# A change to a kernel

A Trainium2 kernel in Tile for eight cores. Each change is traced through the code before it is run; then its result is given, and at the end why.

## The inputs

From the reference program:

~~~python
D_MODEL = 1024
BATCH = 1
SEQ = 512
DEPTH = 2
HEAD_DIM = 64
ROPE_THETA = 10000.0
NORM_EPS = 1e-6
NEG = -1e30
BRANCH_W = D_MODEL // 2
N_BRANCH = 4
NSA_HEADS = BRANCH_W // HEAD_DIM
NSA_KV = 2
NSA_R = NSA_HEADS // NSA_KV
CMP_LEN = 32
CMP_STRIDE = 16
CMP_HIDDEN = 256
SEL_LEN = 64
SEL_TOPK = 16
NSA_WINDOW = 512
SEL_Q_CHUNK = 32
FORCE_BONUS = 1e3
SWA_HEADS = BRANCH_W // HEAD_DIM
SWA_KV = 2
SWA_R = SWA_HEADS // SWA_KV
SWA_WINDOW = 128
Q_BLOCK = 128
CONV_CH = BRANCH_W
CONV_WIDTH = 31
POOL_CH = BRANCH_W
POOL_WINDOWS = (2, 4, 8, 16)
POOL_GROUPS = 4
POOL_GROUP_CH = POOL_CH // POOL_GROUPS
D_FF = ((8 * D_MODEL // 3) + 127) // 128 * 128
FFN_CONV_WIDTH = 3
IN_SIZES = (
    NSA_HEADS * HEAD_DIM,
    3 * 2 * NSA_KV * HEAD_DIM,
    3 * NSA_HEADS,
    SWA_HEADS * HEAD_DIM,
    2 * SWA_KV * HEAD_DIM,
    2 * CONV_CH,
    POOL_CH,
)
IN_COLS = sum(IN_SIZES)
kernel_name = "hybrid_nsa_conformer_pool_swa_block"
_drawn_inputs = setup_float32
def setup_float32(seed: int = 0) -> dict:
    key = jax.random.key(0)
    ks = jax.random.split(key, 24)
    f32 = jnp.float32
    L = DEPTH
    def nrm(k, shape, scale):
        return jax.random.normal(k, shape, f32) * scale
    return {
        "x": nrm(ks[0], (BATCH, SEQ, D_MODEL), 1.0),
        "norm_mix_pre": 1.0 + nrm(ks[1], (L, D_MODEL), 0.05),
        "norm_mix_post": 1.0 + nrm(ks[2], (L, D_MODEL), 0.05),
        "norm_ffn_pre": 1.0 + nrm(ks[3], (L, D_MODEL), 0.05),
        "norm_ffn_post": 1.0 + nrm(ks[4], (L, D_MODEL), 0.05),
        "w_in": nrm(ks[5], (L, D_MODEL, IN_COLS), D_MODEL ** -0.5),
        "nsa_cmp_pos": nrm(ks[6], (L, 2, CMP_LEN, HEAD_DIM), 0.1),
        "nsa_cmp_w1": nrm(ks[7], (L, 2, CMP_LEN * HEAD_DIM, CMP_HIDDEN), (CMP_LEN * HEAD_DIM) ** -0.5),
        "nsa_cmp_w2": nrm(ks[8], (L, 2, CMP_HIDDEN, HEAD_DIM), CMP_HIDDEN ** -0.5),
        "swa_sinks": nrm(ks[9], (L, SWA_HEADS), 0.5),
        "conv_w": nrm(ks[10], (L, CONV_WIDTH, CONV_CH), CONV_WIDTH ** -0.5),
        "conv_b": nrm(ks[11], (L, CONV_CH), 0.01),
        "conv_ln_g": 1.0 + nrm(ks[12], (L, CONV_CH), 0.05),
        "conv_ln_b": nrm(ks[13], (L, CONV_CH), 0.01),
        "pool_w": nrm(ks[14], (L, POOL_GROUPS, POOL_GROUP_CH, POOL_GROUP_CH), POOL_GROUP_CH ** -0.5),
        "pool_scale": 1.0 + nrm(ks[15], (L, POOL_CH), 0.1),
        "w_branch": nrm(ks[16], (L, N_BRANCH, BRANCH_W, D_MODEL), BRANCH_W ** -0.5),
        "w_gate": nrm(ks[17], (L, D_MODEL, N_BRANCH * D_MODEL), D_MODEL ** -0.5),
        "w_o": nrm(ks[18], (L, D_MODEL, D_MODEL), D_MODEL ** -0.5),
        "ffn_w_up": nrm(ks[19], (L, D_MODEL, 2 * D_FF), D_MODEL ** -0.5),
        "ffn_conv_w": nrm(ks[20], (L, FFN_CONV_WIDTH, 2 * D_FF), FFN_CONV_WIDTH ** -0.5),
        "ffn_conv_b": nrm(ks[21], (L, 2 * D_FF), 0.01),
        "ffn_w_down": nrm(ks[22], (L, D_FF, D_MODEL), D_FF ** -0.5),
    }
def setup_float32(seed=0):
    import zlib
    import numpy as np
    out = dict(_drawn_inputs(seed))
    spreads = {}
    factors = {'swa_sinks': 7.055, 'conv_b': 4.637, 'conv_ln_b': 8.0, 'ffn_conv_b': 4.932}
    for name, (base, spread) in spreads.items():
        noise = np.random.default_rng([zlib.crc32(name.encode()), seed]).standard_normal(out[name].shape)
        drawn = base * np.exp(spread * noise) if base else spread * noise
        out[name] = jnp.asarray(drawn.astype(out[name].dtype))
    for name, factor in factors.items():
        out[name] = (out[name] * factor).astype(out[name].dtype)
    return out
def setup_inputs():
    return {k: jnp.asarray(v).astype(jnp.bfloat16) for k, v in setup_float32(0).items()}
~~~

## The kernel

This version passes the check below. Parts that the changes do not touch are left out, as marked.

~~~python
from contextlib import ExitStack
import numpy as np
import ml_dtypes
from concourse import mybir
import concourse.bass as bass
BF = mybir.dt.bfloat16
F32 = mybir.dt.float32
I32 = mybir.dt.int32
AF = mybir.ActivationFunctionType
ALU = mybir.AluOpType
AX = mybir.AxisListType
G8 = [list(range(8))]
# ... lines 13 to 31 left out
def _tables():
# ... lines 33 to 37 left out
    C = np.concatenate([C64, C64], 0)
    S = np.concatenate([S64, S64], 0)
    rope = np.stack([C * 0.125, C, S * 0.125, S], 1)
    ident = np.eye(128)
# ... lines 42 to 51 left out
    ca = np.concatenate([ident, ones], 1)
# ... lines 53 to 72 left out
    for h in range(8):
        gsel[h, :, [h, 8 + h, 16 + h]] = 0.5
# ... lines 75 to 81 stand in the diff
        self.tags = {}
        self.last = 0.0
    def op(self, eng, outs, ins, cost, lat=100.0):
        t = self.clk[eng]
        for a in ins:
            t = max(t, self.ready.get(a.name, 0.0))
        for a in outs:
# ... lines 89 to 100 stand in the diff
class PlannedEngine:
    def __init__(self, eng, key, plan):
        self._eng, self._key, self._plan = eng, key, plan
    def __getattr__(self, name):
# ... lines 105 to 107 left out
        key, plan = self._key, self._plan
        def call(*args, **kw):
            outs = [kw[k] for k in ("out", "accum_out") if kw.get(k) is not None]
            rest = [a for a in args if isinstance(a, bass.AP)]
            if "out" not in kw and rest:
                outs.append(rest.pop(0))
            ins = rest + [v for k, v in kw.items() if isinstance(v, bass.AP) and k not in ("out", "accum_out")]
            n = outs[0].free_size()
            if name == "tensor_reduce" or name == "reduce_sum" or name == "reduce_max":
                n = ins[0].free_size()
            if name == "dma_start":
# ... lines 119 to 125 stand in the diff
                psum = any(a.space == bass.MemoryType.PSUM for a in outs[:1] + ins)
                wide = psum or any(a.dtype == F32 and a.free_size() > 4 for a in outs[:1] + ins)
# ... lines 128 to 133 left out
                plan.op(key, outs, ins, c if key == "DVE" else 2 * c)
            return fn(*args, **kw)
        return call
class Planned:
    def __init__(self, nc, plan):
        self._nc = nc
        self.vector = PlannedEngine(nc.vector, "DVE", plan)
        self.scalar = PlannedEngine(nc.scalar, "ACT", plan)
        self.gpsimd = PlannedEngine(nc.gpsimd, "POOL", plan)
        self.sync = PlannedEngine(nc.sync, "DMA", plan)
    def __getattr__(self, name):
        return getattr(self._nc, name)
def kernel(tc, ins, outs):
    real_nc = tc.nc
    plan = Plan()
# ... lines 149 to 160 left out
    with es:
        cst = es.enter_context(tc.sbuf_pool(name="cst", bufs=1))
        wp = es.enter_context(tc.sbuf_pool(name="wp", bufs=1))
        ap = es.enter_context(tc.sbuf_pool(name="ap", bufs=1))
        hp = es.enter_context(tc.sbuf_pool(name="hp", bufs=2))
        tp = es.enter_context(tc.sbuf_pool(name="tp", bufs=2))
        pp = es.enter_context(tc.psum_pool(name="pp", bufs=1))
        def ps_mm(shape=(128, 256), dt=F32):
            t = pp.tile(list(shape), dt, name="mm", tag="mm", bufs=7)
# ... lines 170 to 182 left out
        W = {}
        held = {}
        def wtile(shape, dt, name, tag=None):
            tag = tag or name
            t = wp.tile(shape, dt, name=name, tag=tag)
            plan.reuse(t, held.get(tag))
            held[tag] = t
            return t
        xf = wtile([128, 4, 1024], BF, name="xf", tag="wu")
        nc.sync.dma_start(out=xf[:, 0:2], in_=ins["x"][0, 0:256, :].rearrange("(i p) d -> p i d", p=128))
        xr = wtile([32, 2, 1024], BF, name="xr", tag="wd")
        ca = cst.tile([128, 256], BF, name="ca")
        nc.sync.dma_start(out=ca[:], in_=ca_d[:, :])
        ident = ca[:, 0:128]
        ones = ca[:, 128:256]
# ... lines 198 to 203 stand in the diff
            g64 = (sp_pid // 4) * 64
# ... lines 205 to 257 stand in the diff
        perm = cb[:, 0:128]
        mdiag = cb[:, 128:256]
        mprev = cb[:, 256:384]
        iddup = cb[:, 384:448]
        prow = cst.tile([16, 2, 128], BF, name="prow")
        nc.gpsimd.dma_start(out=prow[:], in_=ins["nsa_cmp_pos"].rearrange("l o (i a) d -> i (l o) (a d)", a=2))
        nc.gpsimd.dma_start(out=crow[0:31, :, 1], in_=ins["conv_w"].rearrange("l r c -> r l c"))
        nc.gpsimd.dma_start(out=crow[0:30, :, 0], in_=ins["conv_w"][:, 1:31].rearrange("l r c -> r l c"))
        for j, nm in enumerate(("conv_b", "conv_ln_g", "conv_ln_b", "pool_scale")):
            nc.gpsimd.dma_start(out=crow[31 + j:32 + j], in_=ins[nm][:, :].unsqueeze(0).unsqueeze(2).to_broadcast([1, 2, 2, 64]))
        nc.gpsimd.dma_start(out=cb[:], in_=cb_d[:, :])
        rope = cst.tile([128, 4, 512], BF, name="rope")
        nc.gpsimd.dma_start(out=rope[:], in_=rope_d[:, :, :])
        idf = cst.tile([128, 128], F32, name="idf")
        nc.gpsimd.dma_start(out=idf[:], in_=idf_d[:, :])
        cmask = cst.tile([128, 2, 4, 32], F32, name="cmask")
        nc.gpsimd.dma_start(out=cmask[:], in_=cm_d[:, :].rearrange("p (a i n) -> p a i n", a=2, i=4))
        band = cst.tile([128, 3, 128], BF, name="band")
        nc.gpsimd.dma_start(out=band[:], in_=pool_d[:, :].rearrange("(g p) (a t) -> p g a t", p=128, a=3)[:, bass.ds(ac_pid // 2, 1)].squeeze(1))
        gsel = cst.tile([128, 24], F32, name="gsel")
        nc.gpsimd.dma_start(out=gsel[:], in_=gsel_d[:, :].rearrange("(h p) c -> p h c", p=128)[:, bass.ds(ac_pid, 1)].squeeze(1))
        sink = cst.tile([128, 2], BF, name="sink")
# ... lines 280 to 291 left out
        def gvec(kind, l):
            return gn[:, :, 2 * kind + l].unsqueeze(2).to_broadcast([128, 8, 32])
        def newton(v, n, name):
# ... lines 295 to 297 left out
            for _ in range(2):
# ... lines 299 to 303 left out
        def mm(out, lhsT, rhs, start, stop, share=1, **kw):
            n = rhs.free_size() * (4 if rhs.dtype == F32 else 1)
            plan.op("PE", [out], [lhsT, rhs], max(27.0, n / 1.95 / share), 150.0)
            nc.tensor.matmul(out, lhsT=lhsT, rhs=rhs, start=start, stop=stop, **kw)
        def tr(out, in_, idn):
            n = in_.shape[0] * (4 if in_.dtype == F32 else 1)
            plan.op("PE", [out], [in_, idn], max(27.0, n / 1.95), 150.0)
            nc.tensor.transpose(out, in_, idn)
        def sig(name):
# ... lines 313 to 320 stand in the diff
        def run():
            while threads:
                best = None
                now = plan.clk["PE"]
# ... lines 325 to 333 left out
                t = best[1]
# ... lines 335 to 341 stand in the diff
                    y = next(t[3])
                except StopIteration:
                    threads.remove(t)
                    y = None
# ... lines 346 to 352 stand in the diff
                c_.remote_dma_broadcast_einops(dst, src, remote_sem=recv, **kw)
                c_.wait_inc(recv, 16, acquire=[dst])
            t = max(plan.ready.get(src.name, 0.0) + 1000.0, plan.clk["DMA"]) + dst.nbytes() / 360.0
            plan.clk["DMA"] = t
            plan.ready[dst.name] = t + 900.0
            plan.last = max(plan.last, t + 900.0)
# ... lines 359 to 366 left out
        def norm_send(kind, l, h, name, ev):
            x = xT[h]
# ... lines 369 to 371 left out
            nc.vector.tensor_tensor(xg[:], x[:], gvec(kind, l), ALU.mult)
            yield DEP
# ... lines 374 to 380 stand in the diff
        def resid(ps, kind, l, h, eps):
# ... lines 382 to 384 left out
            nc.vector.tensor_tensor(mg[:], ps[:], gvec(kind, l), ALU.mult)
            yield DEP
# ... lines 387 to 389 left out
            nc.vector.tensor_tensor(xT[h][:], xT[h][:], mr[:], ALU.add)
            yield DEP
        hall = {}
        xT = [cst.tile([128, 8, 32], F32, name=f"xT{h}") for h in range(2)]
        sqj = wtile([128, 2, 1024], BF, name="sqj", tag="wb")
        xn = wtile([128, 4, 1024], BF, name="xn", tag="wo")
        def norm_all(h):
# ... lines 397 to 400 left out
            rs = newton(ss, 2, "rs")
# ... lines 402 to 408 stand in the diff
                    tr(px[:, k], xn[:, 2 * h + i, k * 128:(k + 1) * 128], ident)
                nc.vector.tensor_tensor(hl[:].rearrange("p k r t -> p k (r t)")[:, :, i * 128:(i + 1) * 128], px[:],
                                        gn[:, :, 0].unsqueeze(2).to_broadcast([128, 8, 128]), ALU.mult)
                yield NOW
            hall["hall", 0, h] = hl
            sig(f"hall0{h}")
        def load_x():
            yield "c00"
            for h in range(2):
                px = ps_mm([128, 8, 32], BF)
                for k in range(8):
# ... lines 420 to 427 stand in the diff
        lnp = cst.tile([128, 2, 2], F32, name="lnp")
        snk = cst.tile([128, 2, 2], F32, name="snk")
        def consts():
            pc2 = ps_sm([128, 2, 16], BF)
            for l in range(2):
                nc.tensor.transpose(pc2[:, l], prow[:, l], ident[0:16, 0:16])
            nc.vector.tensor_copy(ppos[:], pc2[:])
            pc = ps_sm([128, 2, 36], BF)
            for l in range(2):
                nc.tensor.transpose(pc[:, l, 0:35], crow[:, l].rearrange("r a c -> r (a c)"), ident[0:35, 0:35])
# ... lines 438 to 441 left out
            diag1(0)
        blk2 = cst.tile([128, 2], BF, name="blk2")
# ... lines 444 to 446 left out
        cc = cst.tile([128, 544], BF, name="cc")
        nc.gpsimd.memset(cc[:], 0.0)
        ub = cst.tile([128, 6, 514], BF, name="ub")
# ... lines 450 to 465 left out
        def diag1(l):
            cdiag = wtile([128, 16, 64], BF, name="cdiag", tag="cdiag")
            nc.vector.scalar_tensor_tensor(
                cdiag[:], iddup.unsqueeze(1).to_broadcast([128, 16, 64]), 0.5,
                cpar[:, l, 0:32:2].unsqueeze(2).to_broadcast([128, 16, 64]), ALU.mult, ALU.mult)
            W[l, "cdiag"] = cdiag
        def diag2(l):
            fdiag = wtile([128, 6, 3, 128], BF, name="fdiag", tag="fdiag")
            for t in range(6):
                sz = 128 if t < 4 else 96
                for j in range(3):
                    nc.gpsimd.tensor_scalar(fdiag[0:sz, t, j, 0:sz], ident[0:sz, 0:sz], fpar[0:sz, t, l, j:j + 1], None, ALU.mult)
            W[l, "fdiag"] = fdiag
        def flat(t, k):
            return t[:, k].rearrange("p r t -> p (r t)")
        def M(l, h):
# ... lines 482 to 484 left out
            Wt, w1 = W[l, "W"], W[l, "w1"]
# ... lines 486 to 576 left out
        def C(l, h):
# ... lines 578 to 581 left out
            w2, xal, qs = W[l, "w2"], W[l, h, "xal"], W[l, h, "qs"]
            nc.vector.tensor_copy(hsel[:, :, 16 * h:16 * h + 16], xal[:, bass.ds(dv_g * 4, 4), 4:12].bitcast(BF))
            sig(f"hs{l}{h}")
            yield DEP
            pk = ps_mm([128, 2, 64])
            for ht in range(2):
                mm(pk[0:64, 0, 0:32], w2[:, 0, ht], hsel[:, ht], ht == 0, ht == 1)
            for ht in range(2):
                mm(pk[0:32, 1, :], hsel[:, 2 + ht], w2[:, 1, ht], ht == 0, ht == 1)
            nc.vector.tensor_scalar(kcT[0:64, h], pk[0:64, 0, 0:32], 0.5, None, ALU.mult)
            nc.vector.tensor_scalar(vc[0:32, h], pk[0:32, 1, :], 0.5, None, ALU.mult)
            yield DEP
# ... lines 594 to 600 left out
            nc.vector.tensor_tensor(scm[:], scm[:], cmx[:].unsqueeze(2).to_broadcast([128, 2, 32]), ALU.subtract)
# ... lines 602 to 608 stand in the diff
            yield DEP
            ptc = ps_mm([32, 2, 128], BF)
            for i in range(2):
                tr(ptc[:, i], pcb[:, i], ident)
            nc.vector.tensor_copy(pcT[0:32, h], ptc[:])
            W[l, h, "cmp"] = csum
            sig(f"cmp{l}{h}")
        def A(l, h):
# ... lines 617 to 619 left out
            Wt = W[l, "W"]
            hh = hall["hall", l, h]
# ... lines 622 to 624 left out
            for j in range(2):
                for k in range(8):
                    mm(pqk[:, j], Wt[:, k, j * 128:(j + 1) * 128], flat(hh, k), k == 0, k == 7)
                yield NOW
# ... lines 629 to 632 left out
            W[l, h, "qs"] = qs
            sig(f"q{l}{h}")
            def rope_in(src, n, ti):
                t1 = tp.tile([128, n, 256], BF, name=f"t1{n}")
                nc.vector.tensor_tensor(t1[:], src, rope[:, ti:ti + n, ts], ALU.mult)
                t2 = tp.tile([128, n, 256], BF, name=f"t2{n}")
                nc.vector.tensor_tensor(t2[:], src, rope[:, 2 + ti:2 + ti + n, ts], ALU.mult)
                return t1, t2
            def rope_mm(t1, t2, n):
                pr_ = ps_mm([128, n, 256])
                mm(pr_[:], ident, t1[:], True, False)
                mm(pr_[:], perm, t2[:], False, True)
# ... lines 645 to 651 stand in the diff
                for k in range(8):
                    mm(pt[:], flat(hh, k)[:, i2 * 128:(i2 + 1) * 128], Wt[:, k, 512:856], k == 0, k == 7)
                nc.scalar.activation(vtok[:, i], pt[:, 0:320], AF.Copy)
                nc.scalar.activation(gat[:, i2], pt[:, 320:344], AF.Tanh, scale=0.5)
                yield NOW
                if i2 == 0:
                    pr_ = rope_mm(*rk, 1)
                    nc.scalar.activation(kwr[:, ts], pr_[:, 0], AF.Copy)
                    pr_ = rope_mm(*rq, 2)
# ... lines 661 to 667 stand in the diff
            yield DEP
            st = {}
            def scores(i2):
# ... lines 671 to 679 stand in the diff
                    mm(S[:, 0:n], qr[:, qi], kk[:, 0:n], True, False)
                    mm(S[:, i * 128:n], ident, mdiag, False, True)
                    if h:
                        nc.vector.tensor_reduce(nm[:, b:b + 1], S[:, 0:n], axis=AX.X, op=ALU.max, negate=True)
                        nc.scalar.activation(P[:, b, 0:n], S[:, 0:n], AF.Exp, bias=nm[:, b:b + 1], accum_out=sm[:, b:b + 1])
                if h == 0:
                    nc.vector.tensor_reduce(nm[:], S2[:, :, 0:n], axis=AX.X, op=ALU.max, negate=True)
                    for b in range(2):
                        nc.scalar.activation(P[:, b, 0:n], S2[:, b, 0:n], AF.Exp, bias=nm[:, b:b + 1], accum_out=sm[:, b:b + 1])
                nd = 1 if i == 0 else 2
                j0 = i + 1 - nd
                Sd = ps_mm([128, 2, 128])
                mm(Sd[:, 0:nd], qr[:, qi], kdr[:, j0 * 128:n], True, False)
# ... lines 693 to 704 stand in the diff
            def transposes(i2):
                i, nd, j0, sm, P, Pd = st[i2]
                PT = ps_mm([128, 2, 4, 128], BF)
# ... lines 708 to 719 stand in the diff
            def values(i2):
                csum = W[l, h, "cmp"]
                i, nd, j0, sm, P, Pd, PTs, PTds = st[i2]
                o = ps_mm([128, 4, 64])
                for b in range(2):
                    for j in range(i + 1):
                        mm(o[:, b], PTs[:, b, j], vtok[:, j, b * 64:(b + 1) * 64], j == 0, j == i)
                for j in range(nd):
# ... lines 728 to 738 stand in the diff
                os_ = st[i2, "os"]
                py = ps_mm([64, 2, 128])
                for b in range(3):
                    mm(py[:, 0], os_[:, b], ident, b == 0, b == 2)
                mm(py[:, 1], os_[:, 3], ident, True, True)
                nc.scalar.activation(yad[:, :, i2 * 128:(i2 + 1) * 128], py[:], AF.Copy)
            scores(0)
            yield NOW
# ... lines 747 to 752 left out
                if i:
                    mm(oo, vtok[:, i - 1, 192:320], band[:, 2], False, True)
# ... lines 755 to 760 stand in the diff
            W[l, h, "ybc"] = ybc
            sig(f"pool{l}{h}")
            yield DEP
            transposes(0)
            yield DEP
# ... lines 766 to 768 left out
            yield DEP
            values(1)
            outs_t(0)
            yield DEP
            outs_t(1)
            ad = hp.tile([128, 4, 2, 256], BF, name="ball_ad")
            bcast(ad[:].rearrange("p k n f -> p k (n f)"), yad[:].rearrange("p n f -> p (n f)"), h, repeat="R (p k) f -> S (R p) k f", sizes={"k": 4})
            W[l, h, "ad"] = ad
# ... lines 777 to 782 stand in the diff
            for n2 in ((2, 1), (0, 3)):
                pgt = ps_mm([128, 2, 256])
                for j, n in enumerate(n2):
                    for k in range(8):
                        mm(pgt[:, j], wg[:, k, n], flat(hh, k), k == 0, k == 7)
                    yield NOW
                s0 = 0 if n2[0] == 2 else 2
                nc.scalar.activation(thg[:, s0:s0 + 2], pgt[:], AF.Tanh, scale=0.5)
            W[l, h, "thg"] = thg
            sig(f"thg{l}{h}")
# ... lines 793 to 798 stand in the diff
            pr = []
            for g2, (ns, ev) in enumerate((((2, 1), "bc"), ((0, 3), "ad"))):
                yield f"{ev}{l}{h}"
                ball = W[l, h, ev]
                pu = ps_mm([128, 2, 256])
                for j, n in enumerate(ns):
                    sl = (1 - j) if ev == "bc" else j
                    for k in range(4):
                        mm(pu[:, j], wb[:, n, k], ball[:, k, sl], k == 0, k == 3)
# ... lines 808 to 814 left out
            mloc = hp.tile([128, 8, 32], BF, name="mloc")
            bcast(mloc[:], m2[:].rearrange("p (s f) -> p s f", s=8), h, rearrange="R p S f -> S p R f")
            yield DEP
            wo = W[l, "wo"]
            pmix = ps_mm([128, 8, 32])
# ... lines 820 to 830 stand in the diff
            def up(t):
                sz = 128 if t < 2 else 96
                pu = ps_mm([128, 2, 256])
                for gv in range(2):
                    for k in range(8):
                        mm(pu[0:sz, gv], wu[:, k, gv, t * 128:t * 128 + sz], flat(hh, k), k == 0, k == 7)
                    if gv == 0:
                        yield NOW
# ... lines 839 to 843 left out
            def cv(t):
                sz = 128 if t < 2 else 96
                pv = ps_mm([128, 2, 256])
                for gv in range(2):
                    for j in range(3):
                        mm(pv[0:sz, gv], fdiag[0:sz, 2 * t + gv, j, 0:sz], ub[0:sz, 2 * t + gv, t0 + j:t0 + j + 256], j == 0, j == 2)
                bias = fpar[0:sz, 2 * t, l, 3:4]
                gb = tp.tile([128, 256], BF, name="gb")
                nc.scalar.activation(gb[0:sz], pv[0:sz, 0], AF.Identity, bias=bias)
                g2 = tp.tile([128, 256], BF, name="g2")
                nc.scalar.activation(g2[0:sz], pv[0:sz, 0], AF.Square, bias=bias)
                nc.vector.tensor_scalar(g2[0:sz], g2[0:sz], GA * GB, GA, ALU.mult, ALU.add)
                nc.vector.tensor_tensor(g2[0:sz], g2[0:sz], gb[0:sz], ALU.mult)
                gt = tp.tile([128, 256], BF, name="gt")
                nc.scalar.activation(gt[0:sz], g2[0:sz], AF.Tanh)
                fv = tp.tile([128, 256], BF, name="fv")
                nc.vector.scalar_tensor_tensor(fv[0:sz], pv[0:sz, 1], fpar[0:sz, 2 * t + 1, l, 3:4], gb[0:sz], ALU.add, ALU.mult)
                f = tp.tile([128, 256], BF, name=f"f{t}")
                nc.vector.scalar_tensor_tensor(f[0:sz], gt[0:sz], 1.0, fv[0:sz], ALU.add, ALU.mult)
                fs.append(f)
# ... lines 864 to 877 stand in the diff
                pd = ps_mm([128, 2, 256])
                for j in range(2):
                    for t in range(3):
                        sz = 128 if t < 2 else 96
                        mm(pd[:, j], wd[0:sz, t, (2 * m + j) * 128:(2 * m + j + 1) * 128], fs[t][0:sz], t == 0, t == 2)
# ... lines 883 to 887 left out
                if m < 3:
                    yield NOW
            rloc = hp.tile([128, 8, 256], BF, name="rloc", tag="rloc")
            bcast(rloc[:], part[:].rearrange("p s m f -> p s (m f)"), h, rearrange="R p S f -> S p R f")
            sig(f"fd{l}{h}")
            yield DEP
            pdn = ps_mm([128, 8, 32])
            for r_ in range(8):
                mm(pdn[:].rearrange("p m t -> p (m t)"), ident, rloc[:, r_], r_ == 0, r_ == 7)
            yield from resid(pdn, 3, l, h, 4 * EPS)
            if l == 0:
                yield from norm_send(0, 1, h, "hall", f"hall1{h}")
            else:
                pxo = ps_mm([128, 2, 128])
                for q in range(4):
                    for k in range(2):
                        tr(pxo[q * 32:(q + 1) * 32, k], xT[h][:, 2 * q + k], idf[:])
                xo = tp.tile([128, 256], BF, name="xo")
                nc.vector.tensor_copy(xo[:], pxo[:].rearrange("p k t -> p (k t)"))
                xall = hp.tile([128, 8, 256], BF, name="xall", tag="rloc")
                bcast(xall[:], xo[:], h, repeat="R p f -> S p R f")
                for q in range(4):
                    nc.sync.dma_start(out=outs[0][0, h * 256:(h + 1) * 256].rearrange("(r t) d -> t r d", t=32)[:, :, q * 256:(q + 1) * 256], in_=xall[q * 32:(q + 1) * 32])
        def params():
            yield "c00"
            pf = ps_mm([128, 6, 2, 4], BF)
            for gv in range(2):
                for t in range(3):
                    sz = 128 if t < 2 else 96
                    for l in range(2):
                        tr(pf[0:sz, 2 * t + gv, l], frow[:, l, gv, t * 128:t * 128 + sz], ident[0:4, 0:4])
            for t in range(6):
                sz = 128 if t < 4 else 96
# ... lines 921 to 949 stand in the diff
~~~

## The check

Each version is built for the chip and then run in the instruction-level simulator with its race detector on. The run must end, and the outputs must be finite and agree with the reference within bounds. A version can fail by a data race, a semaphore race, a deadlock, NaN or inf, wrong values, a read of memory that it has not written, or a refusal by the build. The simulator fills memory that was never written with NaN and refuses most reads of bytes that still belong to an earlier tile. Tile gives a tile its slot at its first write; tiles of one tag take their slots in the order in which the code first writes them, while other ready work may be reordered; a deadlock over slots is found when the kernel is built.

## Change 1, to the kernel above

~~~diff
--- before.py
+++ after.py
@@ -75,7 +75,8 @@
     return rope, ca, cb, cm, pool.reshape(512, 384), gsel.reshape(1024, 24)
 class Plan:
     def __init__(self):
-        self.clk = {"PE": 0.0, "ACT": 0.0, "DVE": 0.0, "POOL": 0.0, "DMA": 0.0}
+        self.busy = 0.0
+        self.clk = {"PE": 0.0, "ACT": 0.0, "DVE": 0.0, "POOL": 0.0, "DMA": 0.0, "SP": 0.0}
         self.ready = {}
         self.used = {}
         self.slots = []
@@ -89,12 +90,27 @@
             t = max(t, self.tags.get(a.name, 0.0))
         f = t + cost
         self.clk[eng] = f
+        if eng == "PE":
+            self.busy += cost
         for a in list(ins) + list(outs):
             self.used[a.name] = max(self.used.get(a.name, 0.0), f + lat)
         for a in outs:
             self.ready[a.name] = max(self.ready.get(a.name, 0.0), f + lat)
         if eng != "PE":
             self.last = max(self.last, f + lat)
+    def dma(self, outs, ins, cost):
+        t = self.clk["SP"]
+        for a in ins:
+            t = max(t, self.ready.get(a.name, 0.0))
+        for a in outs:
+            t = max(t, self.tags.get(a.name, 0.0))
+        self.clk["SP"] = t + 100.0
+        f = max(t + 500.0, self.clk["DMA"]) + cost
+        self.clk["DMA"] = f
+        for a in outs:
+            self.ready[a.name] = max(self.ready.get(a.name, 0.0), f + 1400.0)
+        for a in ins:
+            self.used[a.name] = max(self.used.get(a.name, 0.0), f + 1400.0)
     def reuse(self, new, old):
         if old is not None:
             self.tags[new.name] = self.used.get(old.name, 0.0)
@@ -119,7 +135,7 @@
                 bytes_ = outs[0].nbytes()
                 if ins[0].shape[-1] * 2 < 512:
                     bytes_ *= 2
-                plan.op("DMA", outs, ins, bytes_ / 360.0, 1900.0)
+                plan.dma(outs, ins, bytes_ / 360.0)
             elif key == "ACT":
                 plan.op("ACT", outs, ins, 60.0 + 0.83 * n)
             else:
@@ -198,6 +214,14 @@
         nrows = wtile([8, 1024], BF, name="nrows", tag="cdiag")
         for i, nm in enumerate(("norm_mix_pre", "norm_mix_post", "norm_ffn_pre", "norm_ffn_post")):
             nc.sync.dma_start(out=nrows[2 * i:2 * i + 2, :], in_=ins[nm][:, :])
+        LOAD = 2
+        tick = cst.tile([1, 128], BF, name="tick")
+        tock = cst.tile([1, 128], BF, name="tock")
+        ticks = iter(range(128))
+        def gate():
+            i = next(ticks)
+            nc.vector.memset(tick[:, i:i + 1], 0.0)
+            nc.sync.dma_start(out=tock[:, i:i + 1], in_=tick[:, i:i + 1])
         def load_w1(l):
             w_in = ins["w_in"][l].rearrange("(k p) c -> p k c", p=128)
             Wt = wtile([128, 8, 856], BF, name="W")
@@ -205,53 +229,77 @@
             b128 = (sp_pid // 2) * 128 - (sp_pid // 4) * 256
             def ld(dst, n, off):
                 nc.sync.dma_start(out=Wt[:, :, dst:dst + n], in_=w_in[:, :, off if isinstance(off, slice) else bass.ds(off, n)])
+            W[l, "W"] = Wt
             ld(384, 64, b128 + g64 + 512)
             ld(448, 64, sp_pid * 64 + 2584)
+            yield LOAD
             ld(320, 64, sp_pid * 64 + 2072)
             ld(256, 64, g64 + 1024)
+            yield LOAD
             if l == 0:
                 nc.sync.dma_start(out=xf[:, 2:4], in_=ins["x"][0, 256:512, :].rearrange("(i p) d -> p i d", p=128))
             w1 = wtile([128, 16, 128], BF, name="w1")
-            nc.sync.dma_start(out=w1[:], in_=ins["nsa_cmp_w1"][l, 0].rearrange("(i p) h -> p i h", p=128))
+            W[l, "w1"] = w1
+            w1s = ins["nsa_cmp_w1"][l, 0].rearrange("(i p) h -> p i h", p=128)
+            for j in range(2):
+                nc.sync.dma_start(out=w1[:, 8 * j:8 * j + 8], in_=w1s[:, 8 * j:8 * j + 8])
+                yield LOAD
             ld(0, 64, sp_pid * 64)
             ld(64, 64, sp_pid * 64 + 1304)
+            yield LOAD
             ld(128, 64, g64 + 768)
             ld(192, 64, g64 + 1816)
+            yield LOAD
             w2 = wtile([128, 2, 2, 64], BF, name="w2")
+            W[l, "w2"] = w2
             ld(512, 64, g64 + 896)
             ld(576, 64, g64 + 1152)
+            yield LOAD
             ld(640, 64, g64 + 1944)
             ld(704, 128, (sp_pid // 2) * 128 + 3096)
+            yield LOAD
             ld(832, 24, slice(1280, 1304))
             nc.sync.dma_start(out=w2[:].rearrange("p v t d -> p (v t) d"), in_=ins["nsa_cmp_w2"][l].rearrange("v (t p) d -> p (v t) d", p=128))
             if l == 0:
                 for h in range(2):
                     nc.sync.dma_start(out=xr[:, h], in_=ins["x"][0, bass.ds(sp_pid * 32 + h * 256, 32), :])
-            W[l, "W"], W[l, "w1"], W[l, "w2"] = Wt, w1, w2
         def load_w2(l):
             wg = wtile([128, 8, 4, 128], BF, name="wg")
             src = ins["w_gate"][l].rearrange("(k p) (n d) -> p k n d", p=128, n=4)
+            W[l, "wg"] = wg
             for k in range(8):
                 nc.sync.dma_start(out=wg[:, k], in_=src[:, k, :, bass.ds(sp_pid * 128, 128)])
-            W[l, "wg"] = wg
-        def load_w3(l):
+                if k % 2:
+                    yield LOAD
+        def load_w3a(l):
             wb = wtile([128, 4, 4, 128], BF, name="wb")
             nc.sync.dma_start(out=wb[:], in_=ins["w_branch"][l].rearrange("n (q k) d -> q n k d", k=4))
             wo = wtile([128, 8, 1024], BF, name="wo")
             wos = ins["w_o"][l].rearrange("(k p) d -> p k d", p=128)
             for j in range(8):
+                if j % 2 == 0:
+                    yield LOAD
                 nc.sync.dma_start(out=wo[:, j:j + 1], in_=wos[:, j:j + 1])
+            W[l, "wb"], W[l, "wo"] = wb, wo
+        def load_w3b(l):
             wu = wtile([128, 8, 2, 352], BF, name="wu", tag="wu")
             us = ins["ffn_w_up"][l].rearrange("(k p) c -> p k c", p=128)
             for gv in range(2):
                 for k in range(0, 8, 2):
+                    if k:
+                        yield LOAD
                     nc.sync.dma_start(out=wu[:, k:k + 2, gv], in_=us[:, k:k + 2, bass.ds(sp_pid * 352 + gv * 2816, 352)])
+            W[l, "wu"] = wu
+        def load_w3c(l):
             wd = wtile([128, 3, 1024], BF, name="wd", tag="wd")
             for t in range(3):
                 sz = 128 if t < 2 else 96
+                if t == 1:
+                    yield LOAD
                 nc.sync.dma_start(out=wd[0:sz, t], in_=ins["ffn_w_down"][l, t * 128:t * 128 + sz, :])
-            W[l, "wb"], W[l, "wo"], W[l, "wu"], W[l, "wd"] = wb, wo, wu, wd
-        load_w1(0)
+            W[l, "wd"] = wd
+        for _ in load_w1(0):
+            pass
         cb = cst.tile([128, 448], BF, name="cb")
         crow = cst.tile([35, 2, 2, 64], BF, name="crow")
         nc.vector.memset(crow[:], 0.0)
@@ -313,8 +361,6 @@
             EV[name] = plan.last
         threads = []
         warm = pp.tile([128, 512], F32, name="warm")
-        wsrc = cst.tile([128, 512], BF, name="wsrc")
-        nc.vector.memset(wsrc[:], 0.5)
         def spawn(prio, gen):
             threads.append([prio, 0.0, None, gen])
         NOW, DEP = 0, 1
@@ -335,7 +381,7 @@
                 gap = best[0][0] - now
                 if gap > 600.0:
                     for _ in range(int((gap - 300.0) * 0.75 / 263.0)):
-                        nc.tensor.matmul(warm[:], lhsT=ident, rhs=wsrc[:], start=True, stop=True)
+                        nc.tensor.matmul(warm[:], lhsT=ident, rhs=rope[:, 0], start=True, stop=True)
                 plan.clk["PE"] = best[0][0]
                 plan.last = 0.0
                 try:
@@ -346,7 +392,7 @@
                 if isinstance(y, str):
                     t[1], t[2] = 0.0, y
                 else:
-                    t[1], t[2] = (plan.last if y == DEP else 0.0), None
+                    t[1], t[2] = (plan.last if y == DEP else plan.clk["DMA"] - 1600.0 if y == LOAD else 0.0), None
         def bcast(dst, src, h, **kw):
             with tc.collective(replica_groups=G8, shared_outs=[dst], sems=1, stream=f"h{h}") as c_:
                 (recv,) = c_.sems
@@ -374,7 +420,7 @@
             rr = rstd_of(sq, EPS)
             hT = tp.tile([128, 8, 32], BF, name="hT")
             nc.vector.tensor_tensor(hT[:], xg[:], rr, ALU.mult)
-            hl = hp.tile([128, 8, 8, 32], BF, name=name)
+            hl = hp.tile([128, 8, 8, 32], BF, name=name, tag="hall", bufs=3)
             bcast(hl[:], hT[:], h, repeat="R p k f -> S p k R f")
             hall[name, l, h] = hl
             sig(ev)
@@ -402,7 +448,7 @@
             for i in range(2):
                 nc.vector.tensor_scalar(xn[:, 2 * h + i], xf[:, 2 * h + i], rs[:, i:i + 1], None, ALU.mult)
             yield DEP
-            hl = hp.tile([128, 8, 8, 32], BF, name="hall")
+            hl = hp.tile([128, 8, 8, 32], BF, name="hall", tag="hall", bufs=3)
             for i in range(2):
                 px = ps_mm([128, 8, 128], BF)
                 for k in range(8):
@@ -420,8 +466,7 @@
                     tr(px[:, k, :], xr[:, h, k * 128:(k + 1) * 128], ident[0:32, 0:32])
                 nc.vector.tensor_copy(xT[h][:], px[:])
                 yield NOW
-            yield "hall01"
-            load_w3(0)
+            sig("xT")
         cpar = cst.tile([128, 2, 35], F32, name="cpar")
         ppos = cst.tile([128, 2, 16], BF, name="ppos")
         fpar = cst.tile([128, 6, 2, 4], F32, name="fpar")
@@ -602,7 +647,7 @@
             pcm = tp.tile([128, 2, 32], F32, name="pcm")
             nc.scalar.activation(pcm[:], scm[:], AF.Exp)
             yield DEP
-            csum = tp.tile([128, 2], F32, name="csum")
+            csum = tp.tile([128, 2], F32, name="csum", bufs=4)
             nc.vector.reduce_sum(csum[:], pcm[:], axis=AX.X)
             pcb = tp.tile([128, 2, 32], BF, name="pcb")
             nc.vector.tensor_tensor(pcb[:], pcm[:], cmask[:, 1, 2 * h:2 * h + 2], ALU.mult)
@@ -645,7 +690,7 @@
                 return pr_
             rk = rope_in(kwt[:, ts].unsqueeze(1), 1, 1)
             rq = rope_in(qk[:], 2, 0)
-            gat = tp.tile([128, 2, 24], F32, name="gat")
+            gat = tp.tile([128, 2, 24], F32, name="gat", bufs=4)
             for i2 in range(2):
                 i = 2 * h + i2
                 pt = ps_mm([128, 344])
@@ -661,7 +706,7 @@
                     nc.scalar.activation(qr[:, ts], pr_[:, 0], AF.Copy)
                     nc.scalar.activation(ksr[0:64, ts], pr_[0:64, 1], AF.Copy)
                     nc.vector.tensor_copy(kdr[64:128, ts], pr_[64:128, 1])
-            ga = tp.tile([128, 2, 3], F32, name="ga")
+            ga = tp.tile([128, 2, 3], F32, name="ga", bufs=4)
             nc.vector.scalar_tensor_tensor(gat[:], gat[:], 1.0, gsel[:].unsqueeze(1).to_broadcast([128, 2, 24]), ALU.add, ALU.mult)
             nc.vector.reduce_sum(ga[:], gat[:].rearrange("p i (b h) -> p i b h", b=3), axis=AX.X)
             sig(f"kv{l}{h}")
@@ -671,9 +716,9 @@
                 i = 2 * h + i2
                 n = (i + 1) * 128
                 qi = slice(i * 128, n)
-                sm = tp.tile([128, 4], F32, name="sums")
-                nm = tp.tile([128, 2], F32, name="nm")
-                P = tp.tile([128, 2, 512], BF, name="P")
+                sm = tp.tile([128, 4], F32, name="sums", bufs=4)
+                nm = tp.tile([128, 2], F32, name="nm", bufs=4)
+                P = tp.tile([128, 2, 256 + 256 * h], BF, name=f"P{h}")
                 S2 = ps_mm([128, 2, 256]) if h == 0 else None
                 for b, kk in enumerate((ksr, kwr)):
                     S = S2[:, b] if h == 0 else ps_mm([128, 512])[:, :]
@@ -693,12 +738,12 @@
                 mm(Sd[:, nd - 1], ident, mdiag, False, nd == 1)
                 if nd == 2:
                     mm(Sd[:, 0], ident, mprev, False, True)
-                nmi = tp.tile([128, 1], F32, name="nmd")
+                nmi = tp.tile([128, 1], F32, name="nmd", bufs=4)
                 nc.vector.tensor_reduce(nmi[:], Sd[:, 0:nd].rearrange("p a b -> p (a b)"), axis=AX.X, op=ALU.max, negate=True)
                 nc.vector.tensor_tensor(nmi[:], nmi[:], snk[:, l, 1:2], ALU.min)
-                Pd = tp.tile([128, 2, 128], BF, name="Pd")
+                Pd = tp.tile([128, 2, 128], BF, name="Pd", bufs=4)
                 nc.scalar.activation(Pd[:, 0:nd], Sd[:, 0:nd], AF.Exp, bias=nmi[:], accum_out=sm[:, 3:4])
-                ex = tp.tile([128, 1], F32, name="ex")
+                ex = tp.tile([128, 1], F32, name="ex", bufs=4)
                 nc.scalar.activation(ex[:], nmi[:], AF.Exp, bias=snk[:, l, 0:1])
                 nc.vector.tensor_tensor(sm[:, 3:4], sm[:, 3:4], ex[:], ALU.add)
                 st[i2] = (i, nd, j0, sm, P, Pd)
@@ -708,12 +753,12 @@
                 for b in range(2):
                     for j in range(i + 1):
                         tr(PT[:, b, j], P[:, b, j * 128:(j + 1) * 128], ident)
-                PTs = tp.tile([128, 2, 4, 128], BF, name="PTs")
+                PTs = tp.tile([128, 2, 2 + 2 * h, 128], BF, name=f"PTs{h}")
                 nc.vector.tensor_copy(PTs[:, :, 0:i + 1], PT[:, :, 0:i + 1])
                 PTd = ps_mm([128, 2, 128], BF)
                 for j in range(nd):
                     tr(PTd[:, j], Pd[:, j], ident)
-                PTds = tp.tile([128, 2, 128], BF, name="PTds")
+                PTds = tp.tile([128, 2, 128], BF, name="PTds", bufs=4)
                 nc.scalar.activation(PTds[:, 0:nd], PTd[:, 0:nd], AF.Copy)
                 st[i2] += (PTs, PTds)
             yad = tp.tile([64, 2, 256], BF, name="yad")
@@ -728,11 +773,11 @@
                     mm(o[:, 3], PTds[:, j], vtok[:, j0 + j, 128:192], j == 0, j == nd - 1)
                 mm(o[:, 2], pcT[:, h, i2], vc[:, h], True, True)
                 nc.vector.tensor_copy(sm[:, 2:3], csum[:, i2:i2 + 1])
-                cf = tp.tile([128, 4], F32, name="coef")
+                cf = tp.tile([128, 4], F32, name="coef", bufs=4)
                 nc.vector.reciprocal(cf[:], sm[:])
                 nc.vector.tensor_tensor(cf[:, 0:2], cf[:, 0:2], ga[:, i2, 1:3], ALU.mult)
                 nc.vector.tensor_tensor(cf[:, 2:3], cf[:, 2:3], ga[:, i2, 0:1], ALU.mult)
-                os_ = tp.tile([128, 4, 64], BF, name="os")
+                os_ = tp.tile([128, 4, 64], BF, name="os", bufs=4)
                 nc.vector.tensor_tensor(os_[:], o[:], cf[:].unsqueeze(2).to_broadcast([128, 4, 64]), ALU.mult)
                 st[i2, "os"] = os_
             def outs_t(i2):
@@ -755,6 +800,7 @@
             pld = tp.tile([128, 256], BF, name="pld")
             nc.scalar.activation(pld[:], pq[:], AF.Copy)
             scores(1)
+            yield NOW
             pmx = ps_mm([64, 256])
             mm(pmx[:], poolw[:, l], pld[:], True, True)
             nc.vector.tensor_scalar(ybc[:, 1], pmx[:], cpar[0:64, l, 34:35], None, ALU.mult)
@@ -777,6 +823,7 @@
             sig(f"ad{l}{h}")
         def G(l, h):
             yield f"c{l}{h}"
+            yield f"g{l}"
             wg = W[l, "wg"]
             hh = hall["hall", l, h]
             thg = hp.tile([128, 4, 256], BF, name="thg")
@@ -793,6 +840,7 @@
         def R(l, h):
             yield f"bc{l}{h}"
             yield f"thg{l}{h}"
+            yield f"o{l}"
             wb = W[l, "wb"]
             thg = W[l, h, "thg"]
             m2 = tp.tile([128, 256], BF, name="m2")
@@ -820,11 +868,13 @@
             for m in range(8):
                 for r_ in range(8):
                     mm(pmix[:, m], wo[:, r_, m * 128:(m + 1) * 128], mloc[:, r_], r_ == 0, r_ == 7)
+            sig(f"s3{l}{h}")
             yield from resid(pmix, 1, l, h, 4 * EPS)
             yield from norm_send(2, l, h, "hall2", f"hall2{l}{h}")
             yield f"hall2{l}{h}"
             if h:
                 yield f"ub{l}0"
+            yield f"u{l}"
             wu, fdiag, hh = W[l, "wu"], W[l, "fdiag"], hall["hall2", l, h]
             t0 = 256 * h
             fs = []
@@ -864,14 +914,18 @@
             yield from up(0)
             yield NOW
             yield from up(1)
-            cv(0)
             yield NOW
             yield from up(2)
             sig(f"ub{l}{h}")
+            yield NOW
+            cv(0)
+            yield NOW
             cv(1)
-            yield DEP
+            yield NOW
             cv(2)
-            yield DEP
+            sig(f"cv{l}{h}")
+            yield DEP
+            yield f"d{l}"
             wd = W[l, "wd"]
             part = tp.tile([128, 8, 8, 32], BF, name="part", bufs=1)
             for m in range(4):
@@ -921,29 +975,65 @@
                 nc.vector.tensor_copy(fpar[0:sz, t], pf[0:sz, t])
             yield DEP
             diag2(0)
-        def layer1():
-            yield "fd00"
-            load_w1(1)
+        def gated(gen):
+            for y in gen:
+                yield y
+                gate()
+        def loads():
+            yield from gated(load_w2(0))
+            sig("g0")
+            yield "xT"
+            yield from gated(load_w3a(0))
+            sig("o0")
+            yield LOAD
+            gate()
+            yield from gated(load_w3b(0))
+            sig("u0")
+            yield LOAD
+            gate()
+            yield from gated(load_w3c(0))
+            sig("d0")
+            yield "ad01"
+            gate()
+            yield from gated(load_w1(1))
+            diag1(1)
+            sig("wA")
+            yield "thg01"
+            yield LOAD
+            gate()
+            yield from gated(load_w2(1))
+            sig("g1")
+            yield "s301"
+            yield LOAD
+            gate()
+            yield from gated(load_w3a(1))
+            sig("o1")
+            yield "cv01"
+            yield LOAD
+            gate()
+            yield from gated(load_w3b(1))
+            diag2(1)
+            sig("u1")
             yield "fd01"
-            load_w2(1)
-            load_w3(1)
-            diag1(1)
-            diag2(1)
-            sig("w1")
-        def late(gen):
-            yield "w1"
+            yield LOAD
+            gate()
+            yield from gated(load_w3c(1))
+            sig("d1")
+        def late(ev, gen):
+            yield ev
             yield from gen
-        load_w2(0)
         ET = mybir.EngineType
-        with tc.manual_schedule(engines={ET.PE, ET.Activation, ET.DVE}):
+        def prio(kind, l, h):
+            return (1 + kind, l, h)
+        with tc.manual_schedule(engines={ET.PE, ET.Activation, ET.DVE, ET.SP}):
             spawn((0, 0), norm_all(0))
             spawn((0, 1), norm_all(1))
             spawn((5, 0), load_x())
             spawn((5, 1), params())
-            spawn((0, 2), layer1())
+            spawn((0, 2), loads())
             for l in range(2):
                 for h in range(2):
                     for kind, fn in enumerate((R, M, C, A, G)):
                         g_ = fn(l, h)
-                        spawn((1 + kind, l, h), late(g_) if l else g_)
+                        spawn(prio(kind, l, h), late("wA", g_) if l and kind in (1, 2, 3) else g_)
             run()
~~~

### Trace

1. Hunks in order.
- `Plan`: adds `busy`, an "SP" clock and `dma()`; only Python planning numbers.
- `plan.dma` replaces `plan.op("DMA", ...)` for `dma_start`.
- `LOAD = 2`, tiles `tick` and `tock` ([1,128] BF, pool `cst`), and `gate()`, a DVE memset plus a sync DMA.
- `load_w1/w2` become generators; `load_w3` splits into a, b and c. Tags W, w1, w2, wg, wb, wo, wu, wd.
- `wsrc` is removed; the warm matmul reads `rope[:, 0]`.
- Tag "hall" has 3 buffers for both hall and hall2.
- `load_x` signals "xT" in place of loading.
- `tp` tags rise to 4 buffers; `P` and `PTs` become per-half tags with smaller h=0 shapes.
- A NOW yield after `scores(1)`; new waits `g`, `o`, `u`, `d`; signals `s3`, `cv`; `cv(0)` moves after `up(2)`.
- `loads()` replaces `layer1()`; `late` only on kinds 1, 2, 3; SP joins the manual schedule.

2. Gate count. `ticks = iter(range(128))` raises inside a generator if exhausted. Yields per loader: `load_w1` 8 (four pairs of `ld` after the first two pairs and w1 halves: 2+2+4), `load_w2` 4 (k=1,3,5,7), `w3a` 4 (j=0,2,4,6), `w3b` 6 (k=2,4,6 twice), `w3c` 1 (t=1). Layer 0 in `loads`: 4+4+6+1 plus two explicit gates = 17. Layer 1: 8+4+4+6+1 plus five explicit gates = 28. Total 45, below 128. `load_w1(0)` is drained without gates.

3. Gate data. `nc.vector.memset(tick[:, i:i+1], 0.0)` writes the two bytes that `dma_start(out=tock[:, i:i+1], in_=tick[:, i:i+1])` reads; i is new each time. VectorE may write bf16 in SBUF, and a start on 2 bytes is aligned for bf16, as the Trainium skill's SBUF page asks. The same skill's DMA page says that transfers under 512 B do a read-modify-write; the neighbours in `tock` are other gates' bytes, which nothing reads. Values cannot be harmed. The DMA's wait on the memset is Tile's.

4. Warm operand. Who writes `rope[:, 0]`? `nc.gpsimd.dma_start(out=rope[:], in_=rope_d[:, :, :])` stands ahead of `run()`, so the read is a tracked read-after-write. The shape is [128,512] bf16 against a 128x128 `ident`, one 2 KiB bank, with `start=True`; nothing printed reads `warm`. The PE may stall early until rope lands, but Pool's DMA depends on nothing of PE. Closed.

5. Narrower P and PTs. For h=0, i is 0 or 1, so n is 128 or 256 and `P[:, b, 0:n]` fits 256. `PTs[:, :, 0:i + 1]` needs at most 2 blocks of 2. For h=1, i is 2 or 3: n up to 512, and 4 blocks of 4. `values` reads `PTs[:, b, j]` with j up to i, all written. Two slots per tag serve the two i2 of one half; `sums`, `nm`, `Pd`, `PTds`, `coef`, `os`, which both halves share, have four. A(1,h) starts after "wA", which follows "ad01", so layer 1 does not add a fifth and sixth live user.

6. Hall slots: three instead of two plus two. Can the fourth writer take a slot whose readers come later in emission? Usual order: hall00, hall01, hall2_00, hall2_01, hall1_0, hall1_1, hall2_10, hall2_11. The fourth reuses hall00: R(0,1) has by then used ad01 and thg01, and half 0's M, A and G carry better priority. The fifth reuses hall01: if R(0,0) overtakes and hall1_0 comes fourth, it gets hall00's slot, whose readers R(0,0) itself waited for (`bc00`, `thg00`, `ad00`). The sixth reuses hall2_00, fully read at "ub00", which R(0,1) waits for. The seventh reuses hall2_01: `up` of R(0,1) precedes "cv01" but hall2_10 needs only o1, after "s301". If R(0,1) had not yet emitted its `up`, the slot would be held by a later reader. Question: can R(1,0) reach its norm_send that early?

7. Following that. Before hall2_10, R(1,0) needs bc10, thg10, ad10 and o1. These need hall1_0, M, C, A and G of layer 1, and load_w3a(1) with its LOAD waits. R(0,1) after s301 has only its norm, one broadcast and three `up` at the best priority kind. All its waits (u0, ub00) are met long before. Also, if hall2_10 did come before hall1_1, it would be the sixth writer and take hall2_00's slot, already read. hall1_1 as seventh comes from R(0,1) itself, after its own `up`. hall2_11 reuses hall1_0, read by M, A and G of (1,0), each ahead of its (1,1) twin in priority. The order closes by the R threads' own waits: R(1,0) waits for `bc10`, `thg10` (from G(1,0)) and `ad10` ahead of hall2_10, and R(1,1) for `bc11`, `thg11` and `ad11` ahead of hall2_11.

8. Weight reuse in layer 0. The guard "hall01" ahead of `load_w3` is gone. `wb` takes `sqj`'s slot, `wo` takes `xn`'s, `wu` takes `xf`'s, `wd` takes `xr`'s. Is norm_all(1) fully emitted by "xT"? `loads` first runs four `yield LOAD` of `load_w2(0)`, each timed at `plan.clk["DMA"] - 1600`, with all of load_w1(0) and the constants already on that clock. The second half of x sits ahead of w1 and of most W columns in it, so norm_all(1), priority (0,1), has many microseconds to finish its few steps. "xT" further waits for "c00". `xr` is transposed for both halves before `sig("xT")`. Closed by timing of the plan; the line that signals c00 is left out.

9. Weight reuse in layer 1. load_w1(1) follows "ad01", after A(0,1) has read W; w1 and w2 belong to M and C, whose `csum` A(0,1) used in `values`. diag1(1) overwrites cdiag at the same point. wg waits for "thg01"; wb and wo for "s301", placed after the last pmix matmul; wu and fdiag for "cv01", after `cv(2)`; wd for "fd01". Half 0's reads precede by priority, and for fdiag and wu R(0,0) also leads through ub00.

10. Names read. G takes `W[l, "wg"]` after `g{l}`, R takes wb after `o{l}`, `wo` later from the same load, wu and fdiag after `u{l}`, and wd after `d{l}`. fdiag of layer 1 is set by `diag2(1)` before `sig("u1")`; layer 0's comes from `params`, after c00, as before. M, C and A of layer 1 wait for "wA", after W, w1, w2 and cdiag are set.

11. Wait cycle. The chain g0, xT, o0, u0, d0, ad01, wA, thg01, g1, s301, o1, cv01, u1, fd01, d1: each wait needs only earlier signals (fd01 needs d0; cv01 needs u0; thg01 needs g0). No cycle. With SP in program order, each SP wait is on an instruction emitted earlier, as steps 6 to 9 show.

12. FFN reorder. `cv` reads `ub` columns t0 to t0+257. R(1,0) may overwrite columns 256-257, which cv of R(0,1) needs; `yield f"u{l}"` holds it until after "cv01". `part` has one buffer: R(1,0) writes it after d1, after fd01, whose broadcast read it. Within a layer, R(0,0) yields only NOW during the m loop and keeps the better priority. The f tiles have two slots: the third user, R(1,0), depends on R(0,0)'s end through hall1_0. New yields hold no printed PSUM tile: scores' banks and pq are consumed before `yield NOW`, and each cv's `pv` within its step.

13. Space. Growth: P 2048, PTs 2048, Pd, PTds and os 3072, tick and tock 512, small tags under 1 KiB. Saved: one hall slot 4096 and wsrc 1024. Net about 3 KiB; the full total cannot be formed from the printed lines.

14. Weighing. No certain fault was found. The riskiest accesses are the hall reuse, closed by `yield f"ub{l}0"` and the thg/ad waits, and `wo` over `xn`, closed by "xT" plus the LOAD waits. Left-out run and M lines leave some risk of a slot deadlock. The forecast is a pass.

Verdict before the run: it passes the check (chance of passing: 77 in 100).

### Result

The version passed the check.

## Why change 1 passed

A near version deadlocked:

~~~text
concourse.bass_interp.DeadlockException: Deadlock detected!
Tile sums_1021 (needed by I-1028, InstActivation from kernel.py::151) is waiting for a slot of tag 'sums' (without tag= or offset=, a tile's tag is its name) of pool 'tp' (bufs=2); all of that tag's slots are held by sums_786, sums_984.
Tile mm_1079 (needed by I-1080, InstMatmult from kernel.py::355) is waiting for a slot of tag 'mm' (without tag= or offset=, a tile's tag is its name) of pool 'pp' (bufs=7); all of that tag's slots are held by mm_1024, mm_1029, mm_1034, mm_1046, mm_1056, mm_1071, mm_747.
If the tiles on a line above must be live at the same time, raise bufs= for their tag or give some of them another tag.
[cut]
~~~

From that version to this one (the hunks that bear on the fault; 9 others are left out):

~~~diff
--- before.py
+++ after.py
@@ -719,7 +717,7 @@
                 n = (i + 1) * 128
                 qi = slice(i * 128, n)
-                sm = tp.tile([128, 4], F32, name="sums")
-                nm = tp.tile([128, 2], F32, name="nm")
-                P = tp.tile([128, 2, 512], BF, name="P")
+                sm = tp.tile([128, 4], F32, name="sums", bufs=4)
+                nm = tp.tile([128, 2], F32, name="nm", bufs=4)
+                P = tp.tile([128, 2, 256 + 256 * h], BF, name=f"P{h}")
                 S2 = ps_mm([128, 2, 256]) if h == 0 else None
                 for b, kk in enumerate((ksr, kwr)):
@@ -741,10 +739,10 @@
                 if nd == 2:
                     mm(Sd[:, 0], ident, mprev, False, True)
-                nmi = tp.tile([128, 1], F32, name="nmd")
+                nmi = tp.tile([128, 1], F32, name="nmd", bufs=4)
                 nc.vector.tensor_reduce(nmi[:], Sd[:, 0:nd].rearrange("p a b -> p (a b)"), axis=AX.X, op=ALU.max, negate=True)
                 nc.vector.tensor_tensor(nmi[:], nmi[:], snk[:, l, 1:2], ALU.min)
-                Pd = tp.tile([128, 2, 128], BF, name="Pd")
+                Pd = tp.tile([128, 2, 128], BF, name="Pd", bufs=4)
                 nc.scalar.activation(Pd[:, 0:nd], Sd[:, 0:nd], AF.Exp, bias=nmi[:], accum_out=sm[:, 3:4])
-                ex = tp.tile([128, 1], F32, name="ex")
+                ex = tp.tile([128, 1], F32, name="ex", bufs=4)
                 nc.scalar.activation(ex[:], nmi[:], AF.Exp, bias=snk[:, l, 0:1])
                 nc.vector.tensor_tensor(sm[:, 3:4], sm[:, 3:4], ex[:], ALU.add)
@@ -756,10 +754,10 @@
                     for j in range(i + 1):
                         tr(PT[:, b, j], P[:, b, j * 128:(j + 1) * 128], ident)
-                PTs = tp.tile([128, 2, 4, 128], BF, name="PTs")
+                PTs = tp.tile([128, 2, 2 + 2 * h, 128], BF, name=f"PTs{h}")
                 nc.vector.tensor_copy(PTs[:, :, 0:i + 1], PT[:, :, 0:i + 1])
                 PTd = ps_mm([128, 2, 128], BF)
                 for j in range(nd):
                     tr(PTd[:, j], Pd[:, j], ident)
-                PTds = tp.tile([128, 2, 128], BF, name="PTds")
+                PTds = tp.tile([128, 2, 128], BF, name="PTds", bufs=4)
                 nc.scalar.activation(PTds[:, 0:nd], PTd[:, 0:nd], AF.Copy)
                 st[i2] += (PTs, PTds)
@@ -776,9 +774,9 @@
                 mm(o[:, 2], pcT[:, h, i2], vc[:, h], True, True)
                 nc.vector.tensor_copy(sm[:, 2:3], csum[:, i2:i2 + 1])
-                cf = tp.tile([128, 4], F32, name="coef")
+                cf = tp.tile([128, 4], F32, name="coef", bufs=4)
                 nc.vector.reciprocal(cf[:], sm[:])
                 nc.vector.tensor_tensor(cf[:, 0:2], cf[:, 0:2], ga[:, i2, 1:3], ALU.mult)
                 nc.vector.tensor_tensor(cf[:, 2:3], cf[:, 2:3], ga[:, i2, 0:1], ALU.mult)
-                os_ = tp.tile([128, 4, 64], BF, name="os")
+                os_ = tp.tile([128, 4, 64], BF, name="os", bufs=4)
                 nc.vector.tensor_tensor(os_[:], o[:], cf[:].unsqueeze(2).to_broadcast([128, 4, 64]), ALU.mult)
                 st[i2, "os"] = os_
~~~

The easiest place to break is the score statistics of `A`. `sums` is first written by an `Exp` activation (`accum_out=sm[:, b:b + 1]`) and last read by `nc.vector.reciprocal(cf[:], sm[:])` in `values`. When the halves are interleaved in the issue order, up to four are live: two i2 of each half.

The near version left `sums` at `bufs=2`. Its message names I-1028, an activation, needing a third tile while `sums_786` and `sums_984` hold both slots. ACT, DVE and PE follow the emitted order, so releasing a held tile likely needs ACT copies queued behind I-1028, such as `PTds`. Those can never run, and the PE's wait for an `mm` slot likely follows from it. That the two held tiles belong to different halves is likely; the message does not say.

Now `sums`, `nm`, `nmd`, `Pd`, `ex`, `PTds`, `coef` and `os` have four slots, and `P{h}` and `PTs{h}` have two per half, so each of the four scoring blocks has its own. The kernel before the change also had two; its issue order likely kept the uses apart (its order was not printed).

The rule, from the check's text and the message: a slot goes to the first write in code order, and on an engine with a fixed issue order, a wait for a slot while all of that tag's slots are held, and none can be released before work queued later on that engine, is a cycle.

On a chip. No chip run of this version is shown, and a pass in the simulator leaves that open.

The trace in hindsight. The forecast was right. Step 5 decided it: shared tags "have four", and layer 1 adds no fifth live user because `A(1,h)` waits for "wA", which follows "ad01". Step 9 overstates one point: "ub00" is signalled after `up(2)` but before R(0,0)'s `cv` calls, so it covers the reads of `wu` and not those of `fdiag`, which rest on priority alone. The recounts agree: 17 and 28 gates, 45 in all, below 128; growth of 2048, 2048, 3072 and 512 bytes plus 832 for small tags (each tile padded to 32 bytes a partition), less 5120 saved, leaves about 3.3 KiB. Step 5 did not say that two shared slots would deadlock, and step 14 ranked other accesses as riskiest. Step 8 rested on planned time and the unprinted signal of c00, steps 6, 7 and 9 partly on priorities, and step 12 on unprinted writes of `ub`. The pass settles the slot and space doubts for this schedule, and the reuse doubts in the simulator only.

To carry over. When a change lets two halves of a block interleave on engines with a fixed issue order, count the live tiles of each shared tag from first write to last read over both halves, and compare with `bufs`.
